# A change to a kernel

A Trainium2 kernel in Tile. Each change is traced through the code before it is run; then its result is given, and at the end why.

## The inputs

From the reference program:

~~~python
D_MODEL = 1024
BATCH = 1
SEQ = 512
DEPTH = 1
GRID_W = 64
CTX_LEN = 256
N_MIX_GROUPS = 4
D_GROUP = D_MODEL // N_MIX_GROUPS
D_MIX = N_MIX_GROUPS * D_GROUP
A_HEADS = 4
A_QK = 32
A_V = D_GROUP // A_HEADS
Q_BLOCK = 128
ROPE_BASE = 10000.0
B_HEADS = 4
B_DIM = D_GROUP // B_HEADS
WIN_R = 8
WIN_C = 16
POOL_SIZES = (2, 4, 8, 16)
POOL_CH = D_GROUP // len(POOL_SIZES)
HY_CH = D_GROUP
HY_ORDER = 2
HY_SHORT = 3
HY_BANDS = 16
HY_EMB = 1 + 2 * HY_BANDS
HY_HIDDEN = 64
HY_SIN_FREQ = 1.0
HY_MIN_DECAY = math.log(1e-2) / 1.5
HY_MAX_DECAY = math.log(1e-2) / 0.3
D_IN = 2 * A_HEADS * 2 * A_QK + A_HEADS * A_V + 3 * B_HEADS * B_DIM + D_GROUP + (HY_ORDER + 1) * HY_CH
N_EXPERTS = 16
N_EXPERT_GROUPS = 4
TOPK_GROUPS = 1
TOP_K = 2
D_EXPERT = 512
EPS = 1e-6
kernel_name = 'hybrid_diffusion_parallel_heads_moe'
F32 = jnp.float32
_drawn_inputs = setup_inputs
def setup_inputs(seed: int = 0) -> dict:
    key = jax.random.key(seed)
    ks = iter(jax.random.split(key, 40))
    def nrm(shape, s):
        return s * jax.random.normal(next(ks), shape, F32)
    return {
        'x': nrm((BATCH, SEQ, D_MODEL), 1.0),
        'c': nrm((BATCH, D_MODEL), 1.0),
        'ctx': nrm((BATCH, CTX_LEN, D_MODEL), 1.0),
        'c_ctx': nrm((D_MODEL,), 1.0),
        'norm1_g': 1.0 + nrm((DEPTH, D_MODEL), 0.1),
        'norm2_g': 1.0 + nrm((DEPTH, D_MODEL), 0.1),
        'ada_w': nrm((DEPTH, D_MODEL, 6 * D_MODEL), 0.5 * D_MODEL ** -0.5),
        'ada_b': nrm((DEPTH, 6 * D_MODEL), 0.02),
        'w_in': nrm((DEPTH, D_MODEL, D_IN), D_MODEL ** -0.5),
        'w_out': nrm((DEPTH, D_MIX, D_MODEL), D_MIX ** -0.5),
        'a_lambda': nrm((DEPTH, 4, A_QK), 0.1),
        'a_subln_g': 1.0 + nrm((DEPTH, A_V), 0.1),
        'b_rpb': nrm((DEPTH, B_HEADS, 2 * WIN_R - 1, 2 * WIN_C - 1), 0.1),
        'pool_w': nrm((DEPTH, len(POOL_SIZES), POOL_CH, POOL_CH), POOL_CH ** -0.5),
        'pool_scale': 1.0 + nrm((DEPTH, D_GROUP), 0.1),
        'hy_short_w': nrm((DEPTH, HY_SHORT, (HY_ORDER + 1) * HY_CH), 0.5),
        'hy_short_b': nrm((DEPTH, (HY_ORDER + 1) * HY_CH), 0.02),
        'hy_f_w1': nrm((DEPTH, HY_EMB, HY_HIDDEN), HY_EMB ** -0.5),
        'hy_f_b1': nrm((DEPTH, HY_HIDDEN), 0.1),
        'hy_f_w2': nrm((DEPTH, HY_HIDDEN, HY_HIDDEN), HY_HIDDEN ** -0.5),
        'hy_f_b2': nrm((DEPTH, HY_HIDDEN), 0.1),
        'hy_f_w3': nrm((DEPTH, HY_HIDDEN, HY_ORDER * 2 * HY_CH), HY_HIDDEN ** -0.5),
        'hy_f_b3': nrm((DEPTH, HY_ORDER * 2 * HY_CH), 0.1),
        'hy_skip': nrm((DEPTH, HY_ORDER, HY_CH), 0.5),
        'router_w': nrm((D_MODEL, N_EXPERTS), D_MODEL ** -0.5),
        'router_b': nrm((N_EXPERTS,), 0.01),
        'moe_w1': nrm((DEPTH, N_EXPERTS, D_MODEL, D_EXPERT), D_MODEL ** -0.5),
        'moe_w3': nrm((DEPTH, N_EXPERTS, D_MODEL, D_EXPERT), D_MODEL ** -0.5),
        'moe_w2': nrm((DEPTH, N_EXPERTS, D_EXPERT, D_MODEL), D_EXPERT ** -0.5),
        'final_g': 1.0 + nrm((D_MODEL,), 0.1),
    }
def setup_inputs(seed=0):
    import zlib
    import numpy as np
    out = dict(_drawn_inputs(seed))
    spreads = {}
    factors = {'a_lambda': 8.0, 'b_rpb': 32.416, 'a_subln_g': 3.203, 'pool_scale': 3.227}
    for name, (base, spread) in spreads.items():
        noise = np.random.default_rng([zlib.crc32(name.encode()), seed]).standard_normal(out[name].shape)
        drawn = base * np.exp(spread * noise) if base else spread * noise
        out[name] = jnp.asarray(drawn.astype(out[name].dtype))
    for name, factor in factors.items():
        out[name] = (out[name] * factor).astype(out[name].dtype)
    return out
~~~

## The kernel

This version passes the check below. Parts that the changes do not touch are left out, as marked.

~~~python
import math
from contextlib import ExitStack
import concourse.bass as bass
import concourse.tile as tile
from concourse import mybir
from concourse._compat import with_exitstack
F32 = mybir.dt.float32
F32R = mybir.dt.float32r
I32 = mybir.dt.int32
AF = mybir.ActivationFunctionType
ALU = mybir.AluOpType
AX = mybir.AxisListType
PSUM = bass.MemoryType.PSUM
# ... lines 14 to 20 left out
NS = NE + ND
NX = 8
# ... lines 23 to 32 left out
C_TOK = 768
C_BEF = 772
C_VAL = 788
C_KEY = 796
NC_A = 812
OOB = 1024.0
HALF = 0.49609375
W_WIN = (0, 8, 24, 32)
@with_exitstack
def tile_hybrid_block(ctx, tc, ins, out):
    nc = tc.nc
    V, A, G, T, SY = nc.vector, nc.scalar, nc.gpsimd, nc.tensor, nc.sync
    def open_pool(name, side=None, space=None):
        st = ExitStack()
        kw = {"space": space} if space is not None else {"reuse_waits": "tile"}
        if side is not None:
            kw["side"] = side
        return st.enter_context(tc.tile_pool(name=name, bufs=1, **kw)), st
    def classes(pool, *sizes):
        def get(shape, dt, name, bufs=None):
            n = 4 * math.prod(shape[1:])
            for size, cnt in sizes:
                if n <= size:
                    return pool.tile(shape, dt, tag=f"c{size}", name=name, bufs=cnt)
            raise ValueError(name)
        return get
    def f(ap):
        return ap.bitcast(F32)
    def split(hi, lo, src, eng=None):
        A.copy(hi, src)
        (eng or V).tensor_sub(lo, src, f(hi))
    def mm3(ps, a, b, start, stop):
        T.matmul(ps, a[0], b[0], start=start, stop=False)
        T.matmul(ps, a[0], b[1], start=False, stop=False)
        T.matmul(ps, a[1], b[0], start=False, stop=stop)
    cst, _s = open_pool("cst", "left")
    ctx.enter_context(_s)
    rawp, _s = open_pool("rawp", "left")
    ctx.enter_context(_s)
    wsp, _s = open_pool("wsp", "left")
    ctx.enter_context(_s)
    dr = ctx.enter_context(tc.tile_pool(name="dr", bufs=1, space=DRAM))
    NRAW, NWH = 2, 2
    class Weights:
# ... lines 77 to 83 left out
                t = pool.tile([128, 2048], F32, tag=tag, name="raw", bufs=2)
                self.ld[i] = SY.dma_start(t, self.srcs[i][0])
                self.raw[i] = t
        def split(self, upto):
            for i in range(len(self.hi), min(upto, len(self.srcs))):
                self.load(i + 1)
                if not self.srcs[i][1]:
                    self.hi[i] = None
                    continue
                hi = wsp.tile([128, 2048], F32R, tag="wh", name="wh", bufs=NWH)
                lo = wsp.tile([128, 2048], F32R, tag="wl", name="wl", bufs=NWH)
                if len(self.srcs[i]) > 2:
                    self.srcs[i][2](self.raw[i])
                split(hi, lo, self.raw[i], self.srcs[i][1])
                self.hi[i] = [hi, lo]
# ... lines 99 to 101 left out
        def get(self, i):
            self.load(i + 1 + self.ahead)
            self.split(i + 1)
            if self.hi[i] is None:
                return self.raw[i]
            return self.hi[i]
    def behind(ins, first, sync=True):
        kind = mybir.DependencyClass.Sync if sync else mybir.DependencyClass.NoSync
        tc.add_manual_dep(ins.ins, first.ins.name, mybir.DependencyInfo(kind, mybir.DependencyReason.DATA),
                          reason="load order")
    def run(g):
        for _ in g:
# ... lines 114 to 136 left out
    tokid = ca[:, C_TOK:C_TOK + 4]
# ... lines 138 to 150 left out
    epsb = cst.tile([128, 1], F32, name="epsb")
# ... lines 152 to 161 left out
    rowd = dr.tile([4, 1024], F32, name="rowd")
    xld = dr.tile([512, 1024], F32, name="xld")
# ... lines 164 to 166 left out
    def xbank(name, shape=(128, 512)):
        return psx.tile(list(shape), F32, tag="x", name=name, bufs=2)
    def jbank(name, shape=(128, 512)):
        return psx.tile(list(shape), F32, tag="j", name=name, bufs=2)
    def tbank(name, shape=(128, 512)):
        return pst.tile(list(shape), F32, tag="t", name=name, bufs=4)
# ... lines 173 to 176 left out
        return htp.tile(shape, F32R, tag=f"h{i}", name=name, bufs=1)
# ... lines 178 to 180 left out
        A.activation(dst, ssq, AF.Sqrt, scale=1.0 / n, bias=epsb)
        V.reciprocal(dst, dst)
    def load_x(src, nt, first=None):
# ... lines 184 to 219 left out
        V.tensor_scalar(u, p, bias, None, op0=ALU.add)
        V.tensor_scalar(k, u, TWO_PI_INV, MAGIC, op0=ALU.mult, op1=ALU.add)
        V.tensor_scalar(k, k, MAGIC, None, op0=ALU.subtract)
# ... lines 223 to 229 left out
        T.matmul(p, w1s, zt, start=True, stop=True)
# ... lines 231 to 300 left out
    def ada1():
        for c in range(8):
# ... lines 303 to 308 left out
            wv = [t_.rearrange("p (k n) -> p k n", k=8) for t_ in w]
# ... lines 310 to 322 left out
    def modulate(xs, vi):
        nt = len(xs)
        n = nt * 128
        for k in range(8):
# ... lines 327 to 330 left out
            if vi == 0:
                hi, lo = hT[0][k // 4][:, k % 4, :], hT[1][k // 4][:, k % 4, :]
            else:
                hi, lo = hC[0][:, k, :], hC[1][:, k, :]
# ... lines 335 to 376 left out
    srcs, at = [(ins["w_in"][GS[0]], G)], {GS[0]: 0}
    for g, nx in zip(GS, GS[1:] + (None,)):
# ... lines 379 to 387 left out
        at[i, c] = len(srcs)
# ... lines 389 to 419 left out
    def proj_T(g, with_ctx, use, get=None):
# ... lines 421 to 477 left out
        A.activation(u, hb, AF.Identity, scale=shw[:, 6 + ct:7 + ct], bias=shb[:, ct:ct + 1])
# ... lines 479 to 592 left out
    def use_aqk(dst, rope, scale=1.0):
# ... lines 594 to 640 left out
    def attnA():
        avs = aw([128, 6, 256], F32, "av")
        SY.dma_start(avs, avd.rearrange("(j p) c -> p j c", p=128))
        tiles = [(h, qt) for h in range(4) for qt in range(4)]
        qk, ss, st = {}, {}, {}
        def load(h):
            qs = aw([96, 2, 512], F32R, "qst")
            ks = aw([96, 2, 768], F32R, "kst")
            for cmp in range(2):
                r0 = h * 64 + cmp * 32
# ... lines 651 to 667 left out
        def soft(ti, h, qt):
# ... lines 669 to 672 left out
            for cmp in range(2):
                s = ss.pop((h, qt, cmp))
                V.tensor_reduce(ml[:, cmp:cmp + 1], s[:, 0:768], axis=AX.X, op=ALU.min)
                A.activation(e[:, cmp, :], s[:, 0:768], AF.Exp, scale=-1.0, bias=ml[:, cmp:cmp + 1],
                             accum_out=ml[:, 2 + cmp:3 + cmp])
# ... lines 678 to 688 left out
        def outp(h, qt):
# ... lines 690 to 709 left out
            if qt == 3 and h % 2 == 1:
                os_ = st["os"]
# ... lines 712 to 746 left out
        A.activation(q, pl, AF.Copy, scale=-0.125)
# ... lines 748 to 755 left out
    def use_pool(m, pl, pc):
# ... lines 757 to 776 left out
        def fin():
# ... lines 778 to 780 left out
            A.activation(o.rearrange("p (c r) -> p r c", r=8), p.rearrange("p (r c) -> p r c", r=8), AF.Copy,
                         scale=psc[:, m:m + 1])
# ... lines 783 to 791 left out
        for i, _ in enumerate(proj_N(5, put_v(bvd, pw), pw)):
# ... lines 793 to 801 left out
    def attnB():
# ... lines 803 to 820 left out
        tiles = [(h, qt) for h in range(4) for qt in range(4)]
        ld, sB, st = {}, {}, {}
        def load(hp):
# ... lines 824 to 830 left out
            cs_ = slice(hp * 128, hp * 128 + 128)
# ... lines 832 to 834 left out
        def load_bias(h):
            bias = b1[h] if h < 2 else bw([128, 4, 256], F32, "bias", 2)
            SY.dma_start(bias, ins["bias"][h])
            ld["b", h] = bias
        def scores(h, qt):
            bq, bk, _, _ = ld[h // 2]
# ... lines 841 to 851 left out
        for ti, (h, qt) in enumerate(tiles):
# ... lines 853 to 858 left out
            _, _, bv, bvx = ld[h // 2]
            bias = ld["b", h]
# ... lines 861 to 928 left out
    def wo_unit(w, half, j, kh, ks):
# ... lines 930 to 934 left out
        xv = xl[j][:, half * 512:(half + 1) * 512]
# ... lines 936 to 947 left out
        for half in range(2):
# ... lines 949 to 952 left out
        for half in range(2):
# ... lines 954 to 958 left out
    for _ in range(3):
        next(wo_)
    for i, _ in enumerate(fillB):
# ... lines 962 to 983 left out
    T.matmul(p, ones, rsum, start=True, stop=True)
# ... lines 985 to 988 left out
    V.scalar_tensor_tensor(sc2b, sc2b, 1.0, n2b, op0=ALU.add, op1=ALU.mult)
# ... lines 990 to 1003 left out
    def rnorm(j):
        xv = xl[j]
        s1 = we([128, 1024], F32, "xsq")
        r = rs2[:, j:j + 1]
        A.activation(s1, xv, AF.Square, accum_out=r)
# ... lines 1009 to 1016 left out
        for n in range(2):
            cs_ = slice(n * 512, n * 512 + 512)
# ... lines 1019 to 1024 left out
    for n, (j, half) in enumerate(units):
# ... lines 1026 to 1032 left out
    exw = rt_.tile([128, 1], F32, name="exw")
# ... lines 1034 to 1040 left out
    def mp(shape, dt, name):
        tag, n = MB[name]
        return mo_.tile(shape, dt, tag=tag, name=name, bufs=n)
    def small(shape, name, dt=F32):
        return rs_.tile(shape, dt, name=name)
    fl = lambda t: t.rearrange("p a b -> p (a b)")
    jg = lambda t: t.rearrange("p j (g a) -> p (j g) a", a=4)
    b4 = lambda t: t[:, None, :].to_broadcast([128, 4, 16])
    mx = small([128, 4, 1], "r_mx")
    V.tensor_reduce(mx, lg, axis=AX.X, op=ALU.max)
    sco = small([128, 4, 16], "r_sc")
    V.tensor_tensor(sco, lg, mx.to_broadcast([128, 4, 16]), op=ALU.subtract)
    last_act = A.activation(sco, sco, AF.Exp)
    behind(put_h[3](), last_act, False)
    wp_s.close()
    V.tensor_reduce(mx, sco, axis=AX.X, op=ALU.add)
    V.reciprocal(mx, mx)
    V.tensor_tensor(sco, sco, mx.to_broadcast([128, 4, 16]), op=ALU.mult)
    sel = small([128, 4, 16], "r_sel")
    V.tensor_tensor(sel, sco, b4(rbias), op=ALU.add)
# ... lines 1061 to 1066 left out
    V.tensor_reduce(fl(gs), pr, axis=AX.X, op=ALU.max)
    def ranks(dst, src, n, nm):
        t = small([128, n, 4, 2, 4], "rk" + nm)
        o = src[:, :, None, :].to_broadcast([128, n, 4, 4])
        m = src[:, :, :, None].to_broadcast([128, n, 4, 4])
        V.tensor_tensor(t[:, :, :, 0, :], o, m, op=ALU.is_equal)
        V.tensor_tensor(t[:, :, :, 1, :], o, m, op=ALU.is_gt)
        V.tensor_tensor(t[:, :, :, 0, :], t[:, :, :, 0, :], bef[:, None].to_broadcast([128, n, 4, 4]), op=ALU.mult)
        V.tensor_reduce(dst, t.rearrange("p n m a b -> p (n m) (a b)"), axis=AX.X, op=ALU.add)
# ... lines 1076 to 1080 left out
    V.tensor_scalar(gm, grk.rearrange("p j (g o) -> p (j g) o", o=1), 0.5, None, op0=ALU.is_lt)
    oh = small([128, 2, 4, 16], "r_oh")
    for k in range(2):
        V.scalar_tensor_tensor(jg(oh[:, k]), jg(erk), float(k), gm.to_broadcast([128, 16, 4]), op0=ALU.is_equal,
                               op1=ALU.mult)
# ... lines 1086 to 1088 left out
    T.matmul(pc_, ones, fl(M), start=True, stop=True)
    pp_ = xbank("ppos", (128, 64))
    T.matmul(pp_, ltri, fl(M), start=True, stop=True)
    tot = pc_.rearrange("p (j e) -> p j e", j=4)
    cnt = small([128, 16], "r_cnt")
    V.tensor_reduce(cnt, tot.rearrange("p j e -> p e j"), axis=AX.X, op=ALU.add)
    key = small([128, 16], "r_key")
    V.scalar_tensor_tensor(key, cnt, 16.0, ekey, op0=ALU.mult, op1=ALU.add)
    cmp_ = small([128, 16, 16], "r_cmp")
    V.tensor_tensor(cmp_, key[:, None, :].to_broadcast([128, 16, 16]),
                    key[:, :, None].to_broadcast([128, 16, 16]), op=ALU.is_gt)
    rk = small([128, 16], "r_rk")
    V.tensor_reduce(rk, cmp_, axis=AX.X, op=ALU.add)
# ... lines 1102 to 1105 left out
    V.tensor_scalar(un, rk, ND_LO - 0.5, -2.0, op0=ALU.is_gt, op1=ALU.mult)
    V.scalar_tensor_tensor(un, rk, NE - NSM - 0.5, un, op0=ALU.is_gt, op1=ALU.add)
    tb = small([128, 16], "r_tb")
    V.scalar_tensor_tensor(tb, rk, -HALF, wn, op0=ALU.add, op1=ALU.add)
# ... lines 1110 to 1118 left out
    def place(get, base, op):
        s_ = get([128, 4, 16], F32, "p_s")
        v_ = get([128, 4, 16], F32, "p_v")
        V.scalar_tensor_tensor(s_, pos, 1.0 / 128.0, b4(base), op0=ALU.mult, op1=ALU.add)
        V.scalar_tensor_tensor(v_, pos, -1.0 / 64.0, b4(un), op0=ALU.mult, op1=op)
        V.tensor_mul(s_, s_, v_)
        t_ = get([128, 2, 4, 16], F32, "p_t")
        V.tensor_tensor(t_, oh, s_[:, None].to_broadcast([128, 2, 4, 16]), op=ALU.mult)
        sk = get([128, 8], F32, "p_sk")
        V.tensor_reduce(sk.rearrange("p (k j) -> p k j", k=2), t_, axis=AX.X, op=ALU.add)
        q_ = get([128, 8], F32, "p_q")
        V.tensor_scalar(q_, sk, MAGIC, None, op0=ALU.add)
        V.tensor_scalar(q_, q_, MAGIC, None, op0=ALU.subtract)
        r_ = get([128, 8], F32, "p_r")
        V.tensor_sub(r_, sk, q_)
        V.tensor_scalar(r_, r_, 128.0, 128.0 * HALF, op0=ALU.mult, op1=ALU.add)
        return q_, r_
    def spread(ohp, q_, r_, msk, k4, nt):
        o = V.tensor_tensor(ohp[:, k4], iota[:, None, :].to_broadcast([128, 4, 128]),
                        r_[:, k4, None].to_broadcast([128, 4, 128]), op=ALU.is_equal)
        V.tensor_tensor(msk[:, k4], iota[:, None, 0:nt].to_broadcast([128, 4, nt]),
                        q_[:, k4, None].to_broadcast([128, 4, nt]), op=ALU.is_equal)
        return o
    def lookup(p, ohp, oht, msk, val, k4, after=None, vafter=None):
        nt, nv = msk.shape[2], val.shape[2]
        o = V.tensor_tensor(oht[:, k4], msk[:, k4, None, :].to_broadcast([128, 4, nv, nt]),
                        val[:, k4, :, None].to_broadcast([128, 4, nv, nt]), op=ALU.mult)
        if vafter is not None:
            behind(o, vafter, False)
        for i in range(k4.start, k4.stop):
            m = T.matmul(fl(p), ohp[:, i, :], oht[:, i].rearrange("p a b -> p (a b)"), start=(i == 0), stop=(i == 7))
            if after is not None:
                behind(m, after, False)
        return m
    vid = ca[:, C_VAL:C_VAL + 8].rearrange("p (a b) -> p a b", b=1)
    rget = lambda shape, dt, name: small(shape, name, dt)
    q_, r_ = place(rget, tb, ALU.is_gt)
    ohp = mp([128, 8, 128], F32R, "ohp")
# ... lines 1157 to 1159 left out
    halves = (slice(0, 4), slice(4, 8))
    for k4 in halves:
        crit = spread(ohp, q_, r_, msk, k4, NS)
        pid_end = lookup(pid, ohp, oht[0], msk, vid, k4)
    ids = small([128, 1, NS], "r_ids", I32)
    V.tensor_scalar(ids, pid, OOB, None, op0=ALU.add)
    NXG = 2
    order = [0, 1, 8, 9, 2, 10, 3, 11, 4, 12, 5, 13, 6, 14, 7, 15]
    tiles = []
    for s in order:
        for q in range(2 if ND_LO <= s < ND_LO + ND else 1):
            col = s + q + (s > ND_LO) + (s > ND_LO + 1)
            tiles.append((s, q, s >= NE - NSM or (s == ND_LO + 1 and q == 1), col))
    rows_of = lambda k: 64 if tiles[k][2] else 128
# ... lines 1174 to 1176 left out
    tab = {"ids": ids}
    def gather(xg, tix, rows=128):
        return G.indirect_dma_start(out=xg[0:rows], out_offset=None, in_=hld[:, :],
                                    in_offset=bass.IndirectOffsetOnAxis(ap=tab["ids"][0:rows, 0, tix:tix + 1], axis=0),
                                    bounds_check=511, oob_is_err=False)
    for i in range(NXG):
        gin = gather(xgs[i], tiles[i][3], rows_of(i))
    gate = small([128, 2, 4], "r_gate")
    tt = small([128, 2, 4, 16], "r_tt")
    behind(V.tensor_tensor(tt, oh, sco[:, None].to_broadcast([128, 2, 4, 16]), op=ALU.mult), crit, False)
    V.tensor_reduce(gate, tt, axis=AX.X, op=ALU.add)
# ... lines 1188 to 1190 left out
    V.tensor_tensor(gate, gate, gsum[:, None, :].to_broadcast([128, 2, 4]), op=ALU.mult)
    vg = small([128, 8, 2], "r_vg")
# ... lines 1193 to 1195 left out
    V.tensor_copy(vg[:, :, 0], f(ghi))
    V.tensor_sub(vg[:, :, 1], gatef, f(ghi))
    pgt = jbank("pgt", (128, 2, NS))
    for k4 in halves:
        lookup(pgt, ohp, oht[1], msk, vg, k4, pid_end, crit)
    gsl = small([128, NS], "r_gsl")
    A.copy(gsl, pgt[:, 0, :])
    gsl_op = V.tensor_add(gsl, gsl, pgt[:, 1, :])
    tab["gsl"] = gsl
    behind(V.tensor_tensor(cmp_, rk[:, None, :].to_broadcast([128, 16, 16]),
                           iota[:, 0:16, None].to_broadcast([128, 16, 16]), op=ALU.is_equal), crit, False)
    V.tensor_tensor(cmp_, cmp_, iota[:, None, 0:16].to_broadcast([128, 16, 16]), op=ALU.mult)
    eos = small([128, 16], "r_eos")
    V.tensor_reduce(eos, cmp_, axis=AX.X, op=ALU.add)
    eosi = small([128, 16], "r_eosi", I32)
    behind(G.tensor_copy(eosi, eos), gin, False)
    cap = small([128, 16], "r_cap")
    behind(V.tensor_scalar(cap, un, -64.0, None, op0=ALU.mult), crit, False)
    cd = small([128, 16], "r_cd")
    V.tensor_sub(cd, cnt, cap)
    nx = small([128, 16], "r_nx")
    V.tensor_scalar(nx, cd, 0.5, None, op0=ALU.is_gt)
    for th in (128.5, 256.5):
        V.scalar_tensor_tensor(nx, cd, th, nx, op0=ALU.is_gt, op1=ALU.add)
    xi = small([128, 16], "r_xi")
    zz = small([128, 16], "r_zz")
    V.memset(zz, 0.0)
    V.tensor_tensor_scan(xi, nx, zz, 0.0, op0=ALU.add, op1=ALU.add)
    nxi = small([128, 1], "r_nxi", I32)
    V.tensor_copy(nxi, xi[:, 15:16])
    psx_s.close()
    psm, psm_s = open_pool("psm", None, PSUM)
    rc_, rc_s = open_pool("rc", "left")
    ring = ([(r2_, "r2", NR2)] * (NR2 - 2) + [(rb_, "rb", NRB)] * NRB + [(rx_, "rx", NRX)] * NRX +
            [(rawp, "raw", NRAW)] * NRAW + [(r2_, "r2", NR2)] * 2)
    rot = [0]
    def ring_tile(name):
        pool, tag, n = ring[rot[0] % len(ring)]
        rot[0] += 1
        return pool.tile([128, 2048], F32, tag=tag, name=name, bufs=n)
    mw = ins["moe_w"]
    mwr = mw.rearrange("e c p n -> (e c p) n")
    g2b = rb_.tile([128, 1024], F32, tag="gb", name="g2b", bufs=1)
    SY.dma_start(g2b, rowd[3].partition_broadcast(128))
    def x_prep(xg, get, small=False):
        if small:
            xT = get([128, 8, 2, 64], F32R, "xTs")
        else:
            xT = [get([128, 8, 128], F32R, f"xT{q}") for q in range(2)]
        r = 64 if small else 128
        for g in range(2):
            p = psm.tile([128, 4, r], F32, tag="tp", name="tpx", bufs=2)
            for i in range(4):
                k = g * 4 + i
                T.transpose(p[:, i, :], xg[0:r, k * 128:(k + 1) * 128], ident[0:r, 0:r])
            k4 = slice(g * 4, g * 4 + 4)
            if small:
                split(xT[:, k4, 0, :], xT[:, k4, 1, :], p)
            else:
                split(xT[0][:, k4, :], xT[1][:, k4, :], p)
        if small:
            return xT.rearrange("p k a b -> p k (a b)")
        return xT
    def mm(st, ps, x, k, w, start, stop):
        if st["small"]:
            T.matmul(ps, x[:, k, :], w[0], start=start, stop=False)
            T.matmul(ps, x[:, k, :], w[1], start=False, stop=stop)
        else:
            mm3(ps, [t[:, k, :] for t in x], w, start, stop)
    def up(st, c, w):
        if c == 0:
            tag, n = st.get("pt", ("h", 2))
            st["ph"] = psm.tile([128, 2, 512], F32, tag=tag, name="h", bufs=n)
        wv = [t_.rearrange("p (k n) -> p k n", k=4) for t_ in w]
        for i in range(4):
            k = (c // 2) * 4 + i
            mm(st, st["ph"][:, c % 2, :], st["xT"], k, [v[:, i, :] for v in wv], k == 0, k == 7)
    def act(st, tix, get):
        ph = st["ph"]
        r = 128
        if st["small"]:
            r = 64
            sb = get([64, 2, 512], F32, "hsum")
            A.copy(sb, ph[64:128])
            V.tensor_add(sb, ph[0:64], sb)
            ph = sb
        hs = get([r, 512], F32, "hs")
        A.activation(hs, ph[:, 0], AF.Silu)
        V.scalar_tensor_tensor(hs, hs, tab["gsl"][0:r, tix:tix + 1], ph[:, 1], op0=ALU.mult, op1=ALU.mult)
        st["hs"] = hs
    def act_t(st, get):
        r = 64 if st["small"] else 128
        p = psm.tile([128, 4, r], F32, tag="tp", name="tph", bufs=2)
        for i in range(4):
            T.transpose(p[:, i, :], st["hs"][:, i * 128:(i + 1) * 128], ident[0:r, 0:r])
        if st["small"]:
            hx = get([128, 4, 2, 64], F32R, "hxs")
            split(hx[:, :, 0, :], hx[:, :, 1, :], p)
            st["hx"] = hx.rearrange("p k a b -> p k (a b)")
# ... lines 1295 to 1303 stand in the diff
            for n in range(2):
                mm(st, st["py"][:, n, :], st["hx"], fk, [v[:, i, n * 512:(n + 1) * 512] for v in wv], fk == 0, fk == 3)
    def finish(st, tix, get, parts=1):
        r = 64 if st["small"] else 128
        ysb = get([r, 1024], F32, "ysb")
        py = st["py"]
        pf = py.rearrange("p a b -> p (a b)")
        w = 1024 // parts
        for n in range(parts):
            cs_ = slice(n * w, n * w + w)
            if st["small"]:
                A.copy(ysb[:, cs_], pf[64:128, cs_])
                V.tensor_add(ysb[:, cs_], pf[0:64, cs_], ysb[:, cs_])
                V.tensor_mul(ysb[:, cs_], ysb[:, cs_], g2b[0:64, cs_])
            else:
                V.tensor_mul(ysb[:, cs_], pf[:, cs_], g2b[:, cs_])
        G.indirect_dma_start(out=xld[:, :],
                             out_offset=bass.IndirectOffsetOnAxis(ap=tab["ids"][0:r, 0, tix:tix + 1], axis=0),
# ... lines 1322 to 1332 stand in the diff
    ups = lambda s: [(t, c + d) for c in (0, 2) for t in of(s) for d in range(2)]
    downs = lambda s: [(t, c) for t in of(s) for c in (4, 5)]
    steps = ups(order[0])
    for n, s in enumerate(order):
        if n + 1 < NE:
            steps += ups(order[n + 1])
        steps += downs(s)
    first = [steps.index((t, 0)) for t in range(len(tiles))]
    chunks = []
    last_use = {}
    for i, (t, c) in enumerate(steps):
        k = (tiles[t][0], c)
        if k not in chunks:
            chunks.append(k)
        last_use[k] = i
    eids = {}
    wq = {}
    flight = []
    def paced(ins):
        if len(flight) >= 3:
            tc.add_manual_dep(ins.ins, flight[-3].ins.name,
# ... lines 1354 to 1362 stand in the diff
        else:
# ... lines 1364 to 1371 stand in the diff
    def ensure(m):
        n = len(wq)
        while n <= m:
            k = chunks[n]
            while k not in raws:
                kl = loads[len(raws)]
# ... lines 1378 to 1391 stand in the diff
                            last_sub[:] = [o]
                        if n < NW and eng is V:
                            behind(o, gsl_op, False)
            wq[k] = w
            n += 1
    sts = [{"small": t[2]} for t in tiles]
    prepped = [0]
    def prep_next():
        k = prepped[0]
        if k < len(tiles):
            sts[k]["xT"] = x_prep(xgs[k % NXG], mp, tiles[k][2])
            if k + NXG < len(tiles):
                gather(xgs[k % NXG], tiles[k + NXG][3], rows_of(k + NXG))
            prepped[0] += 1
    NDN = 2
    dup = mo_.tile([128, 2, 64], F32, name="dup")
    V.tensor_copy(dup, ident[:, None, 0:64].to_broadcast([128, 2, 64]))
    idf = small([128, NDN], "d_id")
    dense, ohd = [], []
    def dense_ids():
        for i in range(NDN):
            st, tix = sts[len(tiles) - NDN + i], tiles[len(tiles) - NDN + i][3]
            if st["small"]:
                t_ = small([128, 1], "d_t")
                V.tensor_copy(t_, ids[:, 0, tix:tix + 1])
                p = psm.tile([128, 1], F32, tag="tp", name="dup", bufs=2)
                T.matmul(p, fl2(dup), t_, start=True, stop=True)
                V.tensor_copy(idf[:, i:i + 1], p)
            else:
                V.tensor_copy(idf[:, i:i + 1], ids[:, 0, tix:tix + 1])
            ohd.append(mo_.tile([128, 512], F32R, name=f"ohd{i}"))
            for j in range(4):
# ... lines 1424 to 1452 stand in the diff
        if c < 4:
            up(st, c, wq[k])
# ... lines 1455 to 1568 stand in the diff
    rx_s.close()
    r2_s.close()
    psm_s.close()
def _consts():
    import numpy as np
    f32 = np.float32
    c = {}
    pos = np.arange(S)
    t_of = (pos % 8) * 64 + pos // 8
    ca = np.zeros((128, NC_A), f32)
    i = np.arange(128)
    ca[:, C_ID:C_ID + 128] = np.eye(128)
    for m in range(128):
        if m % 32 < 16:
            ca[m + 16, C_ROT + m] = -1.0
        else:
            ca[m - 16, C_ROT + m] = 1.0
    ca[:, C_BONE:C_BONE + 128] = (i[:, None] // 64 == i[None, :] // 64) / 64.0
    ca[:, C_ONES:C_ONES + 128] = 1.0
    ca[:, C_LT:C_LT + 128] = i[:, None] < i[None, :]
    ca[:, C_IOTA:C_IOTA + 128] = i[None, :]
    ca[:, C_TOK:C_TOK + 4] = i[:, None] + 128 * np.arange(4)[None, :]
    ca[:, C_BEF:C_BEF + 16] = (np.arange(4)[None, :] < np.arange(4)[:, None]).reshape(16)
    key = 15.0 - np.arange(16)
    key[0:2] = (2e6, 1e6)
    ca[:, C_KEY:C_KEY + 16] = key
    va = np.zeros((128, 2, 4), f32)
    va[:] = (i[:, None] + 128 * np.arange(4)[None, :] - OOB)[:, None, :]
    ca[:, C_VAL:C_VAL + 8] = va.reshape(128, 8)
    c["ca"] = ca
    inv = f32(10000.0) ** (-np.arange(8, dtype=f32) / f32(8))
    row = (t_of // 64).astype(f32)
    col = (t_of % 64).astype(f32)
    ang = np.concatenate([row[:, None] * inv, col[:, None] * inv], axis=-1).astype(f32)
    cs = np.stack([np.cos(ang), np.sin(ang)], 0).astype(f32)
    c["rope"] = np.ascontiguousarray(cs[:, :, i % 16].transpose(2, 0, 1))
    t = np.arange(S, dtype=f32)
    par = np.concatenate([np.arange(0, S, 2), np.arange(1, S, 2)])
    tn = (t / f32(S - 1)).astype(f32)
    bands = np.linspace(1e-4, 15, 16, dtype=f32)
    ang = (f32(2.0 * math.pi / S) * t[:, None] * bands[None, :]).astype(f32)
    z = np.concatenate([tn[:, None], np.cos(ang), np.sin(ang)], axis=-1).astype(f32)
    c["zt"] = np.ascontiguousarray(z[par].T)
    lo, hi = math.log(1e-2) / 1.5, math.log(1e-2) / 0.3
    deltas = np.abs(np.linspace(lo, hi, 256, dtype=f32))
    dec = np.exp(-tn[:, None] * deltas).astype(f32)
    c["dec"] = np.ascontiguousarray(dec[par].reshape(4, 128, 256).transpose(1, 0, 2))
    s = np.arange(256, dtype=np.float64)
# ... lines 1617 to 1619 left out
    mats = [np.cos(we), np.cos(wo), np.sin(we), np.sin(wo), np.cos(we).T, np.sin(we).T]
# ... lines 1621 to 1630 left out
    for w in (2, 4, 8, 16):
        cnt.append(np.clip(ti + w // 2, 0, S) - np.clip(ti - w // 2, 0, S))
    ic = (f32(1.0) / np.stack(cnt, 0).astype(f32)).astype(f32)
    c["icnt"] = np.ascontiguousarray(ic.repeat(64, axis=0).reshape(2, 128, S).transpose(1, 0, 2))
    return c
def _layout(inp):
# ... lines 1637 to 1645 left out
    colf = lambda a: a.reshape(-1, 128).T
# ... lines 1647 to 1674 left out
    d["fg"] = g["final_g"]
    rpb = np.pad(g["b_rpb"][0], ((0, 0), (0, 1), (0, 1)), constant_values=-BIG)
    bias = np.zeros((4, 128, 4, 256), f32)
    q = np.arange(128)
    kk = np.arange(256)
    for qt in range(4):
# ... lines 1681 to 1688 left out
        bias[:, :, qt, :] = rpb[:, i0, i1]
    d["bias"] = bias
# ... lines 1691 to 1696 left out
def kernel(**inputs):
# ... lines 1698 to 1705 left out
    for name, a in data.items():
        arrays[f"in_{name}_dram"] = a
        aps[name] = nc.dram_tensor(f"in_{name}_dram", a.shape, _mybir.dt.from_np(a.dtype), kind="ExternalInput").ap()
# ... lines 1709 to 1714 left out
~~~

## The check

Each version is built for the chip and then run in the instruction-level simulator with its race detector on. The run must end, and the outputs must be finite and agree with the reference within bounds. A version can fail by a data race, a semaphore race, a deadlock, NaN or inf, wrong values, a read of memory that it has not written, or a refusal by the build. The simulator fills memory that was never written with NaN and refuses most reads of bytes that still belong to an earlier tile. Tile gives a tile its slot at its first write; tiles of one tag take their slots in the order in which the code first writes them, while other ready work may be reordered; a deadlock over slots is found when the kernel is built.

## Change 1, to the kernel above

~~~diff
--- before.py
+++ after.py
@@ -1295,9 +1295,15 @@
         else:
             st["hx"] = [get([128, 4, 128], F32R, f"hx{q}") for q in range(2)]
             split(st["hx"][0], st["hx"][1], p)
-    def down(st, c, w):
+    def down(st, c, w, k_=None):
         if c == 4:
             st["py"] = psm.tile([128, 2, 512], F32, tag="y", name="y", bufs=1)
+        if k_ in byc:
+            wv = [k4v(t_) for t_ in w]
+            for cs_ in cuts(k_):
+                for i in range(4):
+                    mm(st, st["py"][:, c - 4, cs_], st["hx"], i, [v[:, i, cs_] for v in wv], i == 0, i == 3)
+            return
         wv = [t_.rearrange("p (k n) -> p k n", k=2) for t_ in w]
         for i in range(2):
             fk = (c - 4) * 2 + i
@@ -1322,11 +1328,11 @@
                              in_=ysb, in_offset=None, bounds_check=511, oob_is_err=False, compute_op=ALU.add)
     NW = 4
     AHEAD = 3
-    LAST, NLAST = 2, 1
+    LAST, WL = 2, 10
     NPO = 1
     WC = 1280
     def w_moe(i):
-        i %= NW
+        i = (i + 2) % NW
         pool, x, n = (wsp, "", NWH) if i < NWH else (rc_, "2", NW - NWH)
         return [pool.tile([128, 2048], F32R, tag=q + x, name=q, bufs=n) for q in ("wh", "wl")]
     of = lambda s: [t for t, x in enumerate(tiles) if x[0] == s]
@@ -1354,9 +1360,11 @@
                               mybir.DependencyInfo(mybir.DependencyClass.Sync, mybir.DependencyReason.DATA),
                               reason="loads in flight")
         flight.append(ins)
-    def pieces(k):
-        n = LAST if chunks.index(k) >= len(chunks) - NLAST else 1
-        return [slice(i * 2048 // n, (i + 1) * 2048 // n) for i in range(n)]
+    byc = chunks[-2:]
+    def cuts(k):
+        n = LAST if k == chunks[-1] else 1
+        return [slice(i * 512 // n, (i + 1) * 512 // n) for i in range(n)]
+    k4v = lambda t: t.rearrange("p (k n) -> p k n", k=4)
     def load_w(t, s, c):
         if s < 2:
             src = mw[s, c]
@@ -1364,8 +1372,15 @@
             if s not in eids:
                 eids[s] = SY.value_load(eosi[0:1, s:s + 1], min_val=0, max_val=NE - 1)
             src = mw[bass.ds(eids[s], 1), c].rearrange("e p n -> p (e n)")
-        for cs_ in pieces((s, c)):
-            paced(SY.dma_start(t[:, cs_], src[:, cs_]))
+        if (s, c) not in byc:
+            paced(SY.dma_start(t, src))
+            return
+        src = mw[bass.ds(eids[s], 1), 4:6].rearrange("e c p (k n) -> p (e c) k n", k=2)
+        for cs_ in cuts((s, c)):
+            o = (c - 4) * 512
+            for i in range(2):
+                ld = SY.dma_start(k4v(t)[:, 2 * i:2 * i + 2, cs_], src[:, i, :, o + cs_.start:o + cs_.stop])
+            paced(ld)
     loads = [k for k in chunks if k[0] < 2] + [k for k in chunks if k[0] > 1]
     raws = {}
     last_sub = []
@@ -1378,14 +1393,23 @@
                 raws[kl] = ring_tile("mw")
                 load_w(raws[kl], *kl)
             t, w = raws[k], w_moe(n)
-            for ps in pieces(k):
-                ci = A.copy(w[0][:, ps], t[:, ps])
+            cs = cuts(k)
+            for ps in cs:
+                if len(cs) == 1:
+                    v = [t] + w
+                    wc = (0, 0, 2048, 0)[n] if n < NW else WC
+                    end = 2048
+                else:
+                    v = [k4v(x)[:, :, ps] for x in [t] + w]
+                    end = ps.stop - ps.start
+                    wc = WL * end // 16
+                ci = A.copy(v[1], v[0])
                 if n < 4:
                     behind(ci, last_act, False)
-                wc = ps.start + ((0, 0, 2048, 0)[n] if n < NW else WC * (ps.stop - ps.start) // 2048)
-                for eng, cs_ in ((V, slice(ps.start, wc)), (G, slice(wc, ps.stop))):
-                    if cs_.start < cs_.stop:
-                        o = eng.tensor_sub(w[1][:, cs_], t[:, cs_], f(w[0][:, cs_]))
+                for eng, e in ((V, slice(0, wc)), (G, slice(wc, end))):
+                    if e.start < e.stop:
+                        q = [x[..., e] for x in v]
+                        o = eng.tensor_sub(q[2], q[0], f(q[1]))
                         if n == 3:
                             behind(o, gin, False)
                         if eng is V:
@@ -1424,29 +1448,110 @@
                 V.tensor_scalar(ohd[i][:, j * 128:(j + 1) * 128], iota, float(128 * j), idf[:, i:i + 1], op0=ALU.add,
                                 op1=ALU.is_equal)
     fl2 = lambda t: t.rearrange("p a b -> p (a b)")
-    def dense_y(st, get):
-        i = len(dense)
-        oh_ = ohd[i]
-        pf = fl2(st["py"])
-        y = get([128, 1024], F32, "ysb")
-        hi, lo = get([128, 1024], F32R, "yhi"), get([128, 1024], F32R, "ylo")
-        for n in range(2):
-            cs_ = slice(n * 512, n * 512 + 512)
-            o = V.tensor_mul(y[:, cs_], pf[:, cs_], g2b[:, cs_])
-            if i == 0:
-                behind(o, last_sub[0], False)
-            split(hi[:, cs_], lo[:, cs_], y[:, cs_])
-        dense.append((oh_, hi, lo))
+    def dense_y(st, get, n, cs):
+        if n == 0:
+            st["yd"] = [get([128, 1024], *x) for x in ((F32, "ysb"), (F32R, "yhi"), (F32R, "ylo"))]
+        for c in cs:
+            cs_ = slice(n * 512 + c.start, n * 512 + c.stop)
+            y, hi, lo = [t[:, cs_] for t in st["yd"]]
+            V.tensor_mul(y, st["py"][:, n, c], g2b[:, cs_])
+            split(hi, lo, y)
+    fin = []
+    half = lambda t, i: t[:, (i % 2) * 1024:(i % 2) * 1024 + 1024]
+    H = [slice(0, 512), slice(512, 1024)]
+    def reload(xvs):
+        for j in range(4):
+            SY.dma_start(xvs[j], xld[j * 128:(j + 1) * 128, :])
+    def delta(p, j, i, n, c):
+        for q in range(2):
+            T.matmul(p[:, c], ohd[i][:, j * 128:(j + 1) * 128], dst[i]["yd"][1 + q][:, n * 512 + c.start:n * 512 + c.stop],
+                     start=(i == 0 and q == 0), stop=(i == NDN - 1 and q == 1))
+    def gather_half(j, p, n):
+        V.tensor_add(xvs[j][:, H[n]], p, xvs[j][:, H[n]])
+        A.activation(os_[j][:, H[1]], xvs[j][:, H[n]], AF.Square, accum_out=r0[j][:, n:n + 1])
+        if n == 0:
+            G.tensor_mul(os_[j][:, H[0]], xvs[j][:, H[0]], fg[:, H[0]])
+    def overflow():
+        big2 = [ring_tile("fin") for _ in range(5)]
+        xvs = [half(big2[j // 2], j) for j in range(4)]
+        os_ = [half(big2[2 + j // 2], j) for j in range(4)]
+        fg = half(big2[4], 0)
+        r0 = [cst.tile([128, 2], F32, name=f"xr{j}") for j in range(4)]
+        fin.extend([big2, xvs, os_, fg, r0])
+        SY.dma_start(fg, ins["fg"].partition_broadcast(128))
+        reload(xvs)
+        with tc.If(nxv > 0):
+            ov_, ov_s = open_pool("over", "left")
+            big = {"owh": (wsp, "wh", NWH), "owl": (wsp, "wl", NWH)}
+            def ow(shape, dt, name):
+                pool, tag, n = big.get(name, (ov_, name, 1))
+                return pool.tile(shape, dt, tag=tag, name=name, bufs=n)
+            xe = ow([128, NX], F32, "xe")
+            xc = ow([128, 16], F32, "xc")
+            for i in range(NX):
+                V.tensor_scalar(xc, xi, float(i) + 0.5, None, op0=ALU.is_lt)
+                V.tensor_reduce(xe[:, i:i + 1], xc, axis=AX.X, op=ALU.add)
+            V.tensor_scalar_min(xe, xe, 15.0)
+            wi = ow([128, NX, 6], F32, "wi")
+            for i in range(6):
+                V.tensor_scalar(wi[:, :, i], xe, 768.0, 128.0 * i, op0=ALU.mult, op1=ALU.add)
+            V.tensor_tensor(wi, wi, tokid[:, 0:1, None].to_broadcast([128, NX, 6]), op=ALU.add)
+            wix = ow([128, NX, 6], I32, "wix")
+            V.tensor_copy(wix, wi)
+            xb = ow([128, 16], F32, "xb")
+            V.tensor_sub(xb, xi, nx)
+            V.scalar_tensor_tensor(xb, cap, -1.0 / 128.0, xb, op0=ALU.mult, op1=ALU.add)
+            V.tensor_scalar(xb, xb, -HALF, None, op0=ALU.add)
+            q_, r_ = place(ow, xb, ALU.is_le)
+            ohx = ow([128, 8, 128], F32R, "ohx")
+            mskx = ow([128, 8, NX], F32, "mskx")
+            px = []
+            for nm, val in (("i", vid), ("g", vg)):
+                o_ = ow([128, 8, val.shape[2], NX], F32R, "ox" + nm)
+                p = psm.tile([128, val.shape[2], NX], F32, tag="tp", name="px" + nm, bufs=2)
+                for k4 in halves:
+                    if nm == "i":
+                        spread(ohx, q_, r_, mskx, k4, NX)
+                    lookup(p, ohx, o_, mskx, val, k4)
+                px.append(p)
+            tab["ids"] = ow([128, 1, NX], I32, "idx")
+            V.tensor_scalar(tab["ids"], px[0], OOB, None, op0=ALU.add)
+            tab["gsl"] = ow([128, NX], F32, "gsx")
+            A.copy(tab["gsl"], px[1][:, 0, :])
+            V.tensor_add(tab["gsl"], tab["gsl"], px[1][:, 1, :])
+            xo = ow([128, 1024], F32, "xo")
+            V.memset(xo, 0.0)
+            for i in range(NX):
+                st = {"small": False, "pt": ("y", 1)}
+                gather(xo, i)
+                st["xT"] = x_prep(xo, ow)
+                for c in range(6):
+                    t = big2[2]
+                    G.indirect_dma_start(out=t, out_offset=None, in_=mwr,
+                                         in_offset=bass.IndirectOffsetOnAxis(ap=wix[:, i, c:c + 1], axis=0))
+                    w = [ow([128, 2048], F32R, q) for q in ("owh", "owl")]
+                    split(w[0], w[1], t)
+                    if c == 4:
+                        act(st, i, ow)
+                        act_t(st, ow)
+                    (up if c < 4 else down)(st, c, w)
+                finish(st, i, ow)
+            ov_s.close()
+            reload(xvs)
     dense_ids()
     nxv = nc.values_load(nxi[0:1, 0:1], min_val=0, max_val=NX)
+    iov = steps.index((len(tiles) - 1, 4))
     cidx = {k: i for i, k in enumerate(chunks)}
     for i, (t, c) in enumerate(steps):
         k = (tiles[t][0], c)
         m = cidx[k]
         ensure(m)
         for d in range(1, 2):
-            if m + d < len(chunks) and (m + d < NW or last_use[chunks[m + d - NW]] < i):
+            if m + d < len(chunks) - 2 * (i < iov) and (m + d < NW or last_use[chunks[m + d - NW]] < i):
                 ensure(m + d)
+        if i == iov:
+            rc_s.close()
+            overflow()
         st = sts[t]
         while prepped[0] < len(tiles) and first[prepped[0]] <= i + AHEAD:
             prep_next()
@@ -1455,114 +1560,49 @@
         else:
             if c == 4:
                 act_t(st, mp)
-            down(st, c, wq[k])
+            down(st, c, wq[k], k)
         if c == 3:
             act(st, tiles[t][3], mp)
-        if c == 5:
+        if k in byc:
+            dense_y(st, mp, c - 4, cuts(k))
+        elif c == 5:
             if t < len(tiles) - NDN:
                 finish(st, tiles[t][3], mp)
             else:
-                dense_y(st, mp)
-    xv2 = [ring_tile("xv") for _ in range(2)]
-    xvs = [xv2[j // 2][:, (j % 2) * 1024:(j % 2) * 1024 + 1024] for j in range(4)]
-    def reload():
+                for n in range(2):
+                    dense_y(st, mp, n, cuts(k))
+    big2, xvs, os_, fg, r0 = fin
+    dst = sts[len(tiles) - NDN:]
+    whole = slice(0, 512)
+    pd0 = []
+    for j in range(4):
+        if j % 2 == 0:
+            ph = psm.tile([128, 2, 512], F32, tag="h", name="pd", bufs=2)
+        pd0.append(ph[:, j % 2])
+    for i in range(NDN):
         for j in range(4):
-            SY.dma_start(xvs[j], xld[j * 128:(j + 1) * 128, :])
-    def delta(j, i):
-        if i == 0:
-            pds[j] = psm.tile([128, 2, 512], F32, tag="h", name="pd", bufs=2)
-        oh_, hi, lo = dense[i]
-        for n in range(2):
-            for q, y in enumerate((hi, lo)):
-                T.matmul(pds[j][:, n], oh_[:, j * 128:(j + 1) * 128], y[:, n * 512:n * 512 + 512],
-                         start=(i == 0 and q == 0), stop=(i == NDN - 1 and q == 1))
-    pds = {}
-    for j in range(2):
-        delta(j, 0)
-    fg = ring_tile("fg")[:, 0:1024]
-    SY.dma_start(fg, ins["fg"].partition_broadcast(128))
-    reload()
-    rc_s.close()
-    with tc.If(nxv > 0):
-        ov_, ov_s = open_pool("over", "left")
-        big = {"owr": (rawp, "raw", NRAW), "owh": (wsp, "wh", NWH), "owl": (wsp, "wl", NWH)}
-        def ow(shape, dt, name):
-            pool, tag, n = big.get(name, (ov_, name, 1))
-            return pool.tile(shape, dt, tag=tag, name=name, bufs=n)
-        xe = ow([128, NX], F32, "xe")
-        xc = ow([128, 16], F32, "xc")
-        for i in range(NX):
-            V.tensor_scalar(xc, xi, float(i) + 0.5, None, op0=ALU.is_lt)
-            V.tensor_reduce(xe[:, i:i + 1], xc, axis=AX.X, op=ALU.add)
-        V.tensor_scalar_min(xe, xe, 15.0)
-        wi = ow([128, NX, 6], F32, "wi")
-        for i in range(6):
-            V.tensor_scalar(wi[:, :, i], xe, 768.0, 128.0 * i, op0=ALU.mult, op1=ALU.add)
-        V.tensor_tensor(wi, wi, tokid[:, 0:1, None].to_broadcast([128, NX, 6]), op=ALU.add)
-        wix = ow([128, NX, 6], I32, "wix")
-        V.tensor_copy(wix, wi)
-        xb = ow([128, 16], F32, "xb")
-        V.tensor_sub(xb, xi, nx)
-        V.scalar_tensor_tensor(xb, cap, -1.0 / 128.0, xb, op0=ALU.mult, op1=ALU.add)
-        V.tensor_scalar(xb, xb, -HALF, None, op0=ALU.add)
-        q_, r_ = place(ow, xb, ALU.is_le)
-        ohx = ow([128, 8, 128], F32R, "ohx")
-        mskx = ow([128, 8, NX], F32, "mskx")
-        px = []
-        for nm, val in (("i", vid), ("g", vg)):
-            o_ = ow([128, 8, val.shape[2], NX], F32R, "ox" + nm)
-            p = psm.tile([128, val.shape[2], NX], F32, tag="tp", name="px" + nm, bufs=2)
-            for k4 in halves:
-                if nm == "i":
-                    spread(ohx, q_, r_, mskx, k4, NX)
-                lookup(p, ohx, o_, mskx, val, k4)
-            px.append(p)
-        tab["ids"] = ow([128, 1, NX], I32, "idx")
-        V.tensor_scalar(tab["ids"], px[0], OOB, None, op0=ALU.add)
-        tab["gsl"] = ow([128, NX], F32, "gsx")
-        A.copy(tab["gsl"], px[1][:, 0, :])
-        V.tensor_add(tab["gsl"], tab["gsl"], px[1][:, 1, :])
-        g2b = ow([128, 1024], F32, "g2o")
-        SY.dma_start(g2b, rowd[3].partition_broadcast(128))
-        xo = ow([128, 1024], F32, "xo")
-        V.memset(xo, 0.0)
-        for i in range(NX):
-            st = {"small": False, "pt": ("y", 1)}
-            gather(xo, i)
-            st["xT"] = x_prep(xo, ow)
-            for c in range(6):
-                t = ow([128, 2048], F32, "owr")
-                G.indirect_dma_start(out=t, out_offset=None, in_=mwr,
-                                     in_offset=bass.IndirectOffsetOnAxis(ap=wix[:, i, c:c + 1], axis=0))
-                w = [ow([128, 2048], F32R, q) for q in ("owh", "owl")]
-                split(w[0], w[1], t)
-                if c == 4:
-                    act(st, i, ow)
-                    act_t(st, ow)
-                (up if c < 4 else down)(st, c, w)
-            finish(st, i, ow)
-        ov_s.close()
-        reload()
-    A.activation(exw, epsb, AF.Sqrt)
-    fi_, fi_s = open_pool("fin", "left")
+            delta(pd0[j], j, i, 0, whole)
     for j in range(4):
-        xv = xvs[j]
-        for i in range(0 if j > 1 else 1, NDN):
-            delta(j, i)
-        V.tensor_add(xv, fl2(pds[j]), xv)
-        r = cst.tile([128, 1], F32, tag="xr", name="xr", bufs=4)
-        o = fi_.tile([128, 1024], F32, tag="o", name="o", bufs=4)
-        A.activation(o, xv, AF.Square, accum_out=r)
+        gather_half(j, pd0[j], 0)
+    pd1 = []
+    for j in range(4):
+        if j == 2:
+            ph = psm.tile([128, 2, 512], F32, tag="h", name="pd", bufs=2)
+        pd1.append(psm.tile([128, 512], F32, tag="tp", name="pd", bufs=2) if j < 2 else ph[:, j % 2])
+        delta(pd1[j], j, 0, 1, whole)
+    A.activation(exw, f(dst[-1]["yd"][1][:, 1023:1024]), AF.Sqrt, scale=0.0, bias=epsb)
+    for j in range(4):
+        for i in range(1, NDN):
+            delta(pd1[j], j, i, 1, whole)
+    for j in range(4):
+        gather_half(j, pd1[j], 1)
+        r, o = r0[j][:, 0:1], os_[j]
+        V.tensor_add(r, r, r0[j][:, 1:2])
         rstd_of(r, r, 1024.0)
-        for n in range(2):
-            cs_ = slice(n * 512, n * 512 + 512)
-            if j < NPO:
-                A.activation(o[:, cs_], xv[:, cs_], AF.Copy, scale=r)
-                G.tensor_mul(o[:, cs_], o[:, cs_], fg[:, cs_])
-            else:
-                V.scalar_tensor_tensor(o[:, cs_], xv[:, cs_], r, fg[:, cs_], op0=ALU.mult, op1=ALU.mult)
-            SY.dma_start(out[j * 128:(j + 1) * 128, cs_], o[:, cs_])
-    fi_s.close()
+        A.activation(o[:, H[0]], o[:, H[0]], AF.Copy, scale=r)
+        V.scalar_tensor_tensor(o[:, H[1]], xvs[j][:, H[1]], r, fg[:, H[1]], op0=ALU.mult, op1=ALU.mult)
+        for h in H:
+            SY.dma_start(out[j * 128:(j + 1) * 128, h], o[:, h])
     mo_s.close()
     rs_s.close()
     rb_s.close()
~~~

### Trace

1. Hunks in order.
   - `down` gains `k_`. For `byc` chunks it contracts all four k blocks into one bank of tag "y", in `cuts` of columns.
   - Constants: `LAST, WL = 2, 10`. `w_moe` now uses `i = (i + 2) % NW`, which moves chunks between the `wsp` tags wh/wl and the `rc_` tags wh2/wl2.
   - `pieces` becomes `byc`, `cuts` and `k4v`. `load_w` loads the last two chunks by column halves of the model dimension.
   - `ensure` splits weights through views.
   - `dense_y` works per half and is kept in `st["yd"]`. The tail goes into `overflow`, `delta` and `gather_half`. The `If` on `nxv` is now issued inside the step loop at `i == iov`, after `rc_s.close()`.
   - The final stage is rewritten: PSUM tags h and tp, ring tiles instead of the pool "fin", and square sums in two halves.

2. Layout of the `byc` load. `src` is `"e c p (k n) -> p (e c) k n"` over chunks 4:6, and `src[:, i, :, ...]` takes chunk i and both of its k blocks, which go to `k4v(t)[:, 2 * i:2 * i + 2, cs_]`. Slot 2i+k therefore holds block fk = 2i+k, and `down` pairs slot i with `hx` block i. Does the column offset fit? For c = 4, o = 0, and for c = 5, o = 512, with output bank `c - 4`. It is the right product, and `eids[15]` exists because chunk (15,0) was loaded first.

3. The halves of one bank. Chunk (15,5) has two cuts of 256 columns, each opened by `i == 0`. Per the Trainium skill's PSUM page, a starting matmul clears the bank's written bits but leaves the data. The first cut is complete before the second starts, as matmuls finish in order, so its sums survive. Nothing accumulates onto them afterwards.

4. The views in `ensure`. For one cut, `v = [t] + w` and `x[..., e]` takes plain columns. For two cuts, `k4v(x)[:, :, ps]` has 256 columns, `wc = 10 * 256 // 16 = 160`, so V takes 160 and G takes 96 per k block. All operands are in SBUF, so GpSimd is allowed. The two ranges are disjoint and cover 256.

5. Which slots do the last chunks take? There are 16 experts with 6 chunks, so `len(chunks)` is 96. `steps` ends with ups(15), downs(7), downs(15). Indices 88 to 91 are (15,0..3), 92 and 93 are (7,4),(7,5), and 94 and 95 are (15,4),(15,5). `NW = 4` and `NWH = 2`. First trips: n = 0 gives i = 2 and n = 1 gives i = 3, both in `rc_`; n = 2 and 3 land in `wsp`. Middle: n = 50 gives 52 % 4 = 0, `wsp`. Last: n = 92 and 93 give 2 and 3 (`rc_`), n = 94 and 95 give 0 and 1 (`wsp`). So closing `rc_` at `iov` loses nothing that is still to be read: chunk 93 was last used one step before `iov`.

6. The step at `i == iov`, which is (last tile, 4), so m = 94. `ensure(m)` runs first: `w_moe(94)` takes a wh and a wl tile, and the copy and subtracts write them. Next `m + d = 95 < 96 - 0`, and `last_use[chunks[91]] < i` holds, since (15,3) came before downs(7). So `ensure(95)` writes the other wh/wl tiles. Both slots of tags "wh" and "wl" are now given to chunks 94 and 95. Only after that come `rc_s.close()` and `overflow()`.

7. What does `overflow` ask for? `big = {"owh": (wsp, "wh", NWH), "owl": (wsp, "wl", NWH)}`, and inside the `If`, `w = [ow([128, 2048], F32R, q) for q in ("owh", "owl")]` followed by `split(w[0], w[1], t)`. That is a third live tile of tag wh in two slots. It must wait for the release of chunk 94's hi tile. Its readers are the matmuls of `down(st, c, wq[k], k)` in the same step, which the code issues after `overflow()` returns. Chunk 95's readers are one step later still.

8. Could those matmuls be moved ahead of the block, so that the slot frees? The block is scheduled as one unit. The PSUM tag decides it without that: `down` writes a tile of tag "y" with `bufs=1`. Inside the block, `up` uses `"pt": ("y", 1)`, and its tile comes earlier in code order than the last tile's `py`. Tiles of one tag are first written in code order. So overflow's "y" tile precedes `py`; overflow's `up` needs owh; owh needs chunk 94's slot; that slot needs the matmul into `py`. The chain closes on itself.

9. Does the run-time value save it? `nxv` may well be 0, but slots are assigned when the kernel is built, with the block's instructions present. The old code ran the block after every `down`, when wh and wl had no later reader; the move took that away. The guard `- 2 * (i < iov)` keeps chunks 94 and 95 from being taken before `iov`, yet at `iov` itself both `ensure` calls stand above `overflow()`, so it does not help.

10. Other new places, briefly. `tab["ids"]` and `tab["gsl"]` are replaced in `overflow`, but the later steps only reach `dense_y`, which does not read `tab`; `act` of the last tile ran at c == 3. `big2[2]` is reused as the gather buffer, and its later life as `os_` is rewritten by `gather_half` before any read. `xo` is zeroed before its gather. `reload` before and after the block reads `xld`, whose writes Tile tracks. In the tail, two "h" tiles hold `pd0`, one bank per j; `pd1` takes two "tp" banks and a third "h" tile, whose slot frees after `gather_half` of j = 0 and 1. No cycle there. `V.tensor_add(xvs, p, xvs)` has one PSUM input, which is legal.

11. Weighing. The arithmetic of the new load, the split halves and the tail holds up. The fault is the slot cycle on wh/wl between chunks 94 and 95 and the overflow block, reinforced by the one-slot tag "y". It follows from the printed order on every schedule and does not hang on data. The expectation is that the build stops with a deadlock over slots, before any value is computed.

Verdict before the run: it deadlocks (chance of passing: 6 in 100).

### Result

The version deadlocked.

~~~text
DeadlockException: Deadlock detected!
Tile pd_8063 (needed by I-8064, InstMatmult from kernel.py::1467) is waiting for a slot of tag 'h' of pool 'psm' (bufs=2); all of that tag's slots are held by pd_8027, pd_8028.
Tile owh_6783 (needed by I-6672, BassTileConditionalBlock from kernel.py::1483) is waiting for a slot of tag 'wh' of pool 'wsp' (bufs=2); all of that tag's slots are held by wh_6639, wh_6649.
If the tiles on a line above must be live at the same time, raise bufs= for their tag or give some of them another tag.
  line 1750, in kernel: with _tile.TileContext(nc, schedule_with_timeline_sim=True) as tc:
~~~

## Trying a fix

Step 7 found this. Its third wh tile is `owh_6783`, wanted by block I-6672; holders `wh_6639` and `wh_6649` are chunks 94 and 95. `pd_8063` follows: `pd_8027` and `pd_8028` await additions into `xvs`, reloaded in the block. The block must precede both splits, keeping their loads.

~~~diff
--- before.py
+++ after.py
@@ -1546,11 +1546,14 @@
         k = (tiles[t][0], c)
         m = cidx[k]
+        if i == iov:
+            for kl in byc:
+                raws[kl] = ring_tile("mw")
+                load_w(raws[kl], *kl)
+            rc_s.close()
+            overflow()
         ensure(m)
         for d in range(1, 2):
             if m + d < len(chunks) - 2 * (i < iov) and (m + d < NW or last_use[chunks[m + d - NW]] < i):
                 ensure(m + d)
-        if i == iov:
-            rc_s.close()
-            overflow()
         st = sts[t]
         while prepped[0] < len(tiles) and first[prepped[0]] <= i + AHEAD:
~~~

Before `iov` the guard stops at chunk 93, so both wh and wl slots are free for the block once chunks 90 and 91 are read. The last two splits and tag "y" then follow it in code order. The raw loads keep their ring places. The risk is a ring shorter than seven tiles, whose counts are left out, or a hidden fault in the rewritten tail. Both look smaller than the mended cycle. Chance of passing: 77 in 100.

The patched version passed the check.

The run confirms, in the simulator and not on a chip, that issuing the block before the splits of chunks 94 and 95 removes the deadlock. The "h" wait went too, with no PSUM line edited, so it was a consequence. The patch cures the fault and keeps both raw loads ahead of the block; it gives up only splitting those two chunks before it. Nothing printed shows another place to mend.

## Why change 1 failed

The rule that decides the case is the check's: tiles of one tag are first written in code order, and a slot is free again only after the last use of the tile that holds it. A block that borrows a tag must therefore find enough of its slots not held by tiles whose readers follow the block and cannot be moved ahead of it. Here chunks 94 and 95 held both slots of wh and of wl, and left it none. Until change 1 the block's place after the step loop gave this, as no weight tile had a reader left.

On a chip. The build stops while the instructions are being ordered, so no program exists and nothing reaches a chip.

The trace in hindsight. Steps 5 to 8 decided it, and the patched version bears them out: with only the order at `iov` changed, the build goes through. The "y" half of the chain is not named in the message and rests on the code.

Step 10 is false in "the later steps only reach `dense_y`": they also run `act_t` and `down`, neither of which reads `tab`, so its conclusion stands. Its "`reload` before and after the block" is inexact: the second `reload(xvs)` is the last line inside the `tc.If`. Its "No cycle there" for tag "h" holds: the wait that the message lists went away with the blocked conditional.

The doubt in step 9, whether the run-time `nxv` could save it, is settled: the build refused regardless.

To carry over. When a conditional block that borrows a tag's slots is moved earlier into a loop, count which tiles of that tag are already written and have their readers after the block, and see that the tag's `bufs` leaves slots for the block beside them. Do the same for any PSUM tag it shares.
